# A change to a kernel

A Trainium2 kernel in raw Bass. Each change is traced through the code before it is run; then its result is given, and at the end why.

## The inputs

From the reference program:

~~~python
D_MODEL = 2048
BATCH = 1
SEQ = 256
DEPTH = 1
CHUNK = 64
Q_BLOCK = 128
HEAD_DIM = 128
D_MIX = D_MODEL
D_SB = D_MIX // 2
D_CH = D_MIX - D_SB
N_HEADS_SB = D_SB // HEAD_DIM
N_HEADS_CH = D_CH // HEAD_DIM
LEFT_CHUNKS = 8
BAND = LEFT_CHUNKS + 1
REL_CLIP = 256
N_REL = REL_CLIP + CHUNK
D_IN = 4 * D_SB + 4 * D_CH
NORM_EPS = 1e-6
NEG_BIG = -1e30
MLA_NOPE = 128
MLA_ROPE = 64
MLA_V = 128
MLA_HEADS = D_MODEL // MLA_V
MLA_Q_RANK = 768
MLA_KV_RANK = 512
MLA_QK = MLA_NOPE + MLA_ROPE
ROPE_THETA = 10000.0
SWA_HEAD_DIM = 64
SWA_HEADS = D_MODEL // SWA_HEAD_DIM
SWA_KV_HEADS = 4
SWA_GROUP = SWA_HEADS // SWA_KV_HEADS
WINDOW = 128
BLOCK = 128
REL_BUCKETS = 32
REL_MAX_DIST = 128
D_FF = 5632
CONV_WIDTH = 3
EPS = 1e-6
NEG = -1e30
MLA_IN = MLA_Q_RANK + MLA_KV_RANK + MLA_ROPE
SWA_Q = SWA_HEADS * SWA_HEAD_DIM
SWA_KV = SWA_KV_HEADS * SWA_HEAD_DIM
N_BRANCH = 2
IN_COLS = MLA_IN + SWA_Q + 2 * SWA_KV + N_BRANCH * D_MODEL
_drawn_inputs = setup_inputs
def setup_inputs(seed=0):
    out = dict(first_inputs(seed))
    for name, value in second_inputs(seed + 1).items():
        if name != "x":
            out[name + "_2"] = value
    return out
def setup_inputs(seed=0):
    import zlib
    import numpy as np
    out = dict(_drawn_inputs(seed))
    spreads = {}
    factors = {'norm_g': 6.122,
     'q_norm_g': 8.0,
     'k_norm_g': 8.0,
     'rel_bias': 8.0,
     'g_q_lat_2': 50.392,
     'g_kv_lat_2': 23.096,
     'sinks_2': 56.128,
     'conv_b_2': 200.0,
     'c_2': 3.509,
     'w_ada_2': 3.298,
     'b_ada_2': 8.0,
     'g_pre_mix_2': 8.0,
     'g_post_mix_2': 8.0,
     'w_in_2': 4.818,
     'w_uq_2': 5.144,
     'w_ukv_2': 4.839,
     'rel_bias_2': 44.38,
     'w_o_2': 4.82,
     'g_pre_ffn_2': 8.0,
     'g_post_ffn_2': 8.0,
     'w_up_2': 4.689,
     'conv_w_2': 4.679,
     'w_down_2': 4.686}
    for name, (base, spread) in spreads.items():
        noise = np.random.default_rng([zlib.crc32(name.encode()), seed]).standard_normal(out[name].shape)
        drawn = base * np.exp(spread * noise) if base else spread * noise
        out[name] = __import__('jax').numpy.asarray(drawn.astype(out[name].dtype))
    for name, factor in factors.items():
        out[name] = (out[name] * factor).astype(out[name].dtype)
    return out
~~~

## The kernel

This version passes the check below. Parts that the changes do not touch are left out, as marked.

~~~python
from contextlib import ExitStack, contextmanager
import numpy as np
import concourse.bass as bass
from concourse import mybir
F32 = mybir.dt.float32
F32R = mybir.dt.float32r
BF16 = mybir.dt.bfloat16
ALU = mybir.AluOpType
ACT = mybir.ActivationFunctionType
AX = mybir.AxisListType
ds = bass.ds
P = 128
SEQ = 256
ST = SEQ // P
D = 2048
KT = D // P
PANEL = 512
SLOTS = KT // 2
AHEAD = 3
RING = 4
# ... lines 21 to 27 left out
MLA_H, ROPE, Q_RANK, KV_RANK = 16, 64, 768, 512
QT, VT = Q_RANK // P, KV_RANK // P
# ... lines 30 to 39 left out
SH1, SC1, GT1, SH2, SC2, GT2 = range(6)
class Tally:
    def __init__(self, eng, credits):
        self.eng, self.credits = eng, credits
# ... lines 44 to 47 left out
        if self.i is not None and key in self.stride:
# ... lines 49 to 52 left out
    def ready(self, sem, k=1):
        return self._next(("ready", sem.name), k) + self.credits.get(sem.name, 0)
    def free(self, sem, k=1):
        return self._next(("free", sem.name), k)
    def skip(self, sem, k=1, what="ready"):
# ... lines 58 to 64 left out
        before = dict(self.count)
# ... lines 66 to 74 left out
def block_kernel(nc, x, norm_g, w_in, q_norm_g, k_norm_g, rel_bias, w_out, c_2, w_ada_2, b_ada_2,
# ... lines 76 to 79 left out
    with ctx:
        def sb(name, shape, dt=F32):
            return ctx.enter_context(nc.sbuf_tensor(name, shape, dt))
        semaphores = {}
        credits = {"chunk_used": RING, "acc_free0": 1, "acc_free1": 1,
                   "ada_done": 2, "qk_transposed": 1, "qkT_full": 1, "scores_done": 1, "s_read": 1,
# ... lines 86 to 89 left out
        def sem(name):
            s = ctx.enter_context(nc.semaphore(name))
            semaphores[name] = s
            return s
# ... lines 94 to 98 left out
        latT_hi = sb("latT_hi", [P, QT + VT, SEQ], F32R)
        latT_lo = sb("latT_lo", [P, QT + VT, SEQ], F32R)
# ... lines 101 to 104 left out
        X = rows(0, D)
        QKV_B = rows(0, 3 * N_B * HD)
        QKV_A = rows(6144, 3 * N_A * HD)
        ADA_1 = arena[:, 12288:12288 + 2 * D]
        ADA_SC2 = arena[:, 16384:16384 + D]
        PARAM = arena[:, 16384:16384 + 768].rearrange("p (t n) -> p t n", t=6)
        QN_T = arena[:, 0:MLA_H * SEQ]
        QR = rows(4096, MLA_H * ROPE)
# ... lines 113 to 118 stand in the diff
        X_SQ = arena[:, 6144:6144 + 1024]
        MIX = rows(4096, D)
        G_MIX = arena[:, 8192:8192 + D]
        G_FFN = arena[:, 4096:4096 + D]
        H_FFN = rows(6144, D)
        YT = arena[:, 6144:6144 + FT * SEQ].rearrange("p (f t) -> p f t", f=FT)
        JUNK = arena[:, 10240:10240 + 8 * PANEL].rearrange("p (b n) -> p b n", b=8)
        B_MIX = arena[:, 4096:4096 + D]
        ADA_GT1 = arena[:, 6144:6144 + D]
        ADA_SH2 = [arena[:, at:at + D] for at in (14336, 10240)]
        ADA_GT2 = arena[:, 17408:17408 + D]
# ... lines 130 to 141 left out
        tri = sb("tri", [P, P])
        minus1 = sb("minus1", [P, P])
# ... lines 144 to 149 stand in the diff
        gains = sb("gains", [P, 4, KT])
        zero_c = sb("zero_c", [P, 1])
# ... lines 152 to 163 left out
        PS = ctx.enter_context(nc.psum_tensor("PS", [P, 8, 512], F32))
# ... lines 165 to 181 left out
        x1_dram = nc.dram_tensor("x1_rows", (SEQ, D), F32, kind="Internal").ap()
# ... lines 183 to 191 left out
        ada_done = sem("ada_done")
# ... lines 193 to 205 left out
        var_ready, std_ready = sem("var_ready"), sem("std_ready")
# ... lines 207 to 212 stand in the diff
        scores_done, s_read, nm_full = sem("scores_done"), sem("s_read"), sem("nm_full")
# ... lines 214 to 225 left out
        k_acc, k_out, v_acc, v_out = sem("k_acc"), sem("k_out"), sem("v_acc"), sem("v_out")
# ... lines 227 to 235 left out
        def give(eng, *names):
            for name in names:
                eng.nop().then_inc(semaphores[name], credits[name])
# ... lines 239 to 260 left out
        X_PIECES = ((0, 256), (256, 512), (512, 1024), (1024, 1536), (1536, D))
# ... lines 262 to 265 left out
        B_SPREAD = 4
# ... lines 267 to 279 left out
        def _(sp):
# ... lines 281 to 296 left out
            def load_ada(row, c0):
                j = n_ada[0] % 2
                n_ada[0] += 1
                sp.wait_ge(ada_done, T.free(ada_done))
                sp.dma_start(ada_raw[:, j, :], w_ada_2[0, ds(row, P), ds(c0, 1024)]).then_inc(ada_landed[j], 16)
# ... lines 302 to 309 left out
            def panels(n, w, c0, following, beside=None, block=lambda j: j, **strides):
                strides = dict(ready_lo_ready=8, **strides)
                if n > 1:
                    with T.loop(n - 1, **strides) as i:
                        panel(w, i * PANEL + c0, lambda j: load_chunk(w, block(j), i * PANEL + (c0 + PANEL)),
                              None if beside is None else lambda slot: beside(i, slot), block=block)
                last = c0 + PANEL * (n - 1)
                panel(w, last, following, None if beside is None else lambda slot: beside(n - 1, slot), block=block)
# ... lines 318 to 327 left out
            def g1_ada(kt0):
                def beside(i, slot):
                    if slot % 2 == 0:
                        load_ada(i * P + kt0 * P, (SH1, SC1)[slot // 4] * D + 1024 * (slot // 2 % 2))
                return beside
# ... lines 333 to 344 left out
            def first_ada(slot):
                if slot in (0, 1, 3, 4):
                    load_ada(0, 1024 * (slot - slot // 3))
# ... lines 348 to 353 left out
            def ada_piece(part, kt0, last=None):
                def beside(i, slot):
                    if last is not None and i is last:
                        slot = {5: 6, 6: 7}.get(slot, slot)
                    if slot % 2 == 0:
                        load_ada(i * (2 * P) + (kt0 + slot // 4) * P, part * D + 1024 * (slot // 2 % 2))
                return beside
# ... lines 361 to 368 left out
            def load_ukv(j):
                load(w_ukv_2[0, P * (j % VT):P * (j % VT + 1), 1024 * (j // VT):1024 * (j // VT + 1)])
# ... lines 371 to 382 stand in the diff
            panels(4, W_IN2, C_G + D, upto(W_O, 0), ada_piece(GT1, 8), free_ada_done=4)
            def load_up(j, c0):
                src = w_up_2[0, 4 * P * (j // 2):4 * P * (j // 2 + 1), ds(c0 + (j % 2) * FF, 2 * P)]
                load(src.rearrange("(k p) n -> p k n", p=P))
            def load_down(kt, half):
                load(w_down_2[0, ds(kt * P, P), 1024 * half:1024 * (half + 1)])
            def sh2_beside(p):
                def beside(slot):
                    if slot in O_PIECES[p]:
                        kt, half = late_piece(p, slot)
                        load_ada(kt * P, SH2 * D + 1024 * half)
                return beside
            for p in range(4):
                panel(W_O, PANEL * p, upto(W_O, PANEL * (p + 1)) if p < 3 else lambda j: load_up(j, 0), sh2_beside(p))
            def up_panel(p, kt=None, last=False):
                for slot in range(SLOTS):
# ... lines 399 to 404 left out
                    if kt is not None and slot in (1, 5):
                        load_ada(kt * P, GT2 * D + 1024 * (slot // 4))
# ... lines 407 to 412 left out
            with T.loop(FT // 2 - 2, ready_lo_ready=4) as i:
                for j in range(2):
                    for half in range(2):
                        load_down(i * 2 + (2 + j), half)
            for half in range(2):
                for j in range(2):
                    load_down(FT - 2 + j, half)
            for k, (s, b) in enumerate(FINAL_ORDER):
                cols = slice(PANEL * b, PANEL * (b + 1))
# ... lines 422 to 425 left out
                sp.dma_start(out[0, s * P:(s + 1) * P, cols], X[:, s, cols]).then_inc(stored, 16)
            sp.wait_ge(stored, 16 * 4 * ST)
        @block.gpsimd
        def _(pool):
            T = Tally(pool, credits)
# ... lines 431 to 468 left out
            pool.wait_ge(acc_free[1], credits["acc_free1"] + 9)
            pool.wait_ge(qk_transposed, credits["qk_transposed"] + N_B)
# ... lines 471 to 476 left out
            pool.wait_ge(s_read, credits["s_read"] + N_B)
# ... lines 478 to 481 left out
            def rope(dst, src, heads, done):
# ... lines 483 to 491 left out
                nc.gpsimd.tensor_tensor(dst[:, :, 0:w], dst[:, :, 0:w], tmp_r[:, :, 0:w], ALU.add).then_inc(done, 1)
            T.skip(pool_step, 15)
            pool.wait_ge(mod_ready, 2)
            nc.gpsimd.memset(ADA_SH2[0], 0.0).then_inc(acc_zeroed, 1)
# ... lines 496 to 503 left out
            pool.wait_ge(acc_free[1], credits["acc_free1"] + 16 + 4 + 3)
# ... lines 505 to 522 left out
            pool.wait_ge(o_ready, credits["o_ready"] + N_B + MLA_H // 2)
            nc.gpsimd.memset(ADA_GT1, 0.0).then_inc(acc_zeroed, 1)
# ... lines 525 to 532 left out
            pool.wait_ge(acc_free[1], credits["acc_free1"] + 16 + 4 + 4 + 1)
# ... lines 534 to 542 left out
            pool.wait_ge(s_read, credits["s_read"] + N_B + MLA_H)
# ... lines 544 to 550 left out
            pool.wait_ge(o_ready, credits["o_ready"] + N_B + MLA_H)
            nc.gpsimd.memset(ADA_SH2[1], 0.0).then_inc(acc_zeroed, 1)
            nc.gpsimd.dma_start(G_MIX, bass.AP(g_post_mix_2.tensor, 0, [[0, P], [1, D]])).then_inc(row_landed, 16)
            pool.wait_ge(x_saved, 32)
            pool.wait_ge(gates_used, credits["gates_used"] + 4 + 4 + 4)
            nc.gpsimd.dma_start(B_MIX, bass.AP(b_ada_2.tensor, GT1 * D, [[0, P], [1, D]])).then_inc(row_landed, 16)
# ... lines 557 to 559 left out
            nc.gpsimd.memset(ADA_GT2, 0.0).then_inc(acc_zeroed, 1)
            pool.wait_ge(acc_zeroed, 6)
            nc.gpsimd.dma_start(ADA_GT2[0:1, :], b_ada_2[:, GT2 * D:(GT2 + 1) * D]).then_inc(ffn_row_landed, 16)
            pool.wait_ge(rows_ready, 8)
            nc.gpsimd.dma_start(G_FFN, bass.AP(g_post_ffn_2.tensor, 0, [[0, P], [1, D]])).then_inc(ffn_row_landed, 16)
        @block.scalar
        def _(act):
            T = Tally(act, credits)
            n = [0]
            def split(width=PANEL):
# ... lines 570 to 573 left out
                nc.scalar.activation(part_of(w_hi, m, width), part_of(raw, m, width), ACT.Copy).then_inc(hi_ready, 1)
# ... lines 575 to 589 left out
            def columns_hi(j, dst, gain=None, shift=None, banks=B_T):
                act.wait_ge(rows_T, T.ready(rows_T))
                bank = PS[:, banks + j % 4, :]
# ... lines 593 to 619 left out
            def after_T(kind, j=0):
                act.wait_ge(qk_transposed, T.ready(qk_transposed))
                act.wait_ge(scores_done, T.free(scores_done))
                if kind == "mla":
                    T.skip(scores_done, 1, "free")
                    nc.scalar.activation(qrT, PS[:, B_S1, 0:SEQ], ACT.Copy).then_inc(qkT_full, 1)
# ... lines 626 to 661 left out
            def sb_T():
# ... lines 663 to 665 left out
                nc.scalar.activation(qkT[:, SEQ:], PS[:, B_T, SEQ:], ACT.Copy).then_inc(sb_qkT, 1)
# ... lines 667 to 707 left out
            def x_square(s, half):
                for j in range(3 + 2 * half):
                    act.wait_ge(x_landed[j], 16)
                nc.scalar.activation(X_SQ, X[:, s, 1024 * half:1024 * (half + 1)], ACT.Square,
                                     accum_out=squares[:, 2 * s + half:2 * s + half + 1]).then_inc(act_step, 1)
# ... lines 713 to 781 left out
            def panel(start=None, before=None, func=None, gates=GATES[1], ahead=0, more=0):
                for slot in range(SLOTS):
                    if slot >= ahead:
                        split()
                    if func is not None and slot == (SLOTS - 1 if start else SLOTS - 2):
                        table_for(func)
                    if slot == SLOTS - 1 and func is not None:
                        gate(func, gates, inv_x if func == ACT.Silu else None)
                        for _ in range(more):
                            split()
# ... lines 792 to 797 stand in the diff
                        split()
                    if slot >= SLOTS - EARLY:
                        columns_hi(slot - (SLOTS - EARLY), aT_hi, banks=B_ROT)
                    if slot == SLOTS - 2:
                        table_for(func)
                    if slot == SLOTS - 1:
# ... lines 804 to 814 stand in the diff
                panel(start, before, ACT.Silu, GATES[0], ahead=int(p > 0), more=1)
            turning_panel(ACT.Silu, GATES[0], ahead=1)
# ... lines 817 to 822 left out
            turned_panel(None)
# ... lines 824 to 830 left out
            def last_x1_square(s):
                act.wait_ge(acc_free[s], T.ready(acc_free[s]))
                square(X[:, s, 3 * PANEL:D], squares[:, 3 + 4 * s:4 + 4 * s], X_SQ)
# ... lines 834 to 857 left out
            for slot in range(SLOTS):
                if slot == SLOTS - 1:
                    for s in range(ST):
                        products(s)
                        nc.scalar.activation(KR[:, s, :], PS[:, s, LAT - 2 * PANEL - ROPE:LAT - 2 * PANEL], ACT.Copy)
                        nc.scalar.activation(LATR[:, s, 2 * PANEL:LAT], PS[:, s, 0:LAT - 2 * PANEL], ACT.Copy)\
# ... lines 864 to 872 left out
            for e in range(2):
                part = slice(ROPE * e, ROPE * (e + 1))
# ... lines 875 to 877 left out
            for g in range(4):
                for k in range(QT):
                    if k == QT - 1:
                        for a in range(2):
                            act.wait_ge(q_acc, 2 * g + a + 1)
                            nc.scalar.activation(QN_T[:, 1024 * g + PANEL * a:1024 * g + PANEL * (a + 1)], PS[:, a, :],
                                                 ACT.Copy).then_inc(q_out, 1)
                        act.wait_ge(chunk_used, T.ready(chunk_used, QT))
                        nc.scalar.activation(QR[:, :, SEQ * g:SEQ * (g + 1)], PS[:, 2, :].rearrange("p (s n) -> p s n", s=ST),
                                             ACT.Copy).then_inc(q_out, 1)
                    split(lat_width(4 * SLOTS + AHEAD + QT * g + k))
                    if g == 0 and k < 4:
                        part, s = divmod(k, ST)
                        act.wait_ge(acc_free[s], 1 + 16 + 4 + 3)
                        square(LATR[:, s, 0:Q_RANK] if part == 0 else LATR[:, s, Q_RANK:Q_RANK + KV_RANK],
# ... lines 893 to 897 left out
            for g in range(4):
                for k in range(VT):
                    if k == VT - 1:
                        for s in range(ST):
# ... lines 902 to 905 left out
                            nc.scalar.activation(V[:, s, PANEL * g:PANEL * (g + 1)], PS[:, 2 + s, :], ACT.Copy,
                                                 scale=stat[:, 12 + s:13 + s]).then_inc(v_out, 1)
# ... lines 908 to 931 left out
                    act.wait_ge(acc_free[s], 1 + N_PANELS - 4 + p + 1)
                    square(MIX[:, s, PANEL * p:PANEL * (p + 1)], sums[:, 8 * s + 4 + p:8 * s + 5 + p], SQ)
# ... lines 934 to 940 stand in the diff
                    split()
                mix_squares(p)
                split()
                gained_squares(p)
            seam_4 = (GROUPS, T_SEAM_4, lambda k: gains[:, 1, k:k + 1], lambda k: mod[:, SH2, k:k + 1], B_UP1)
# ... lines 946 to 968 left out
            def cross(b, bank, parts=(0, 1)):
                if b == 0 and 1 in parts:
                    act.wait_ge(chunk_used, T.ready(chunk_used, SLOTS))
                for k in parts:
                    last = nc.scalar.activation(halves[b][k], PS[:, bank + 2 * k, SEQ:2 * SEQ], ACT.Copy)
# ... lines 974 to 985 left out
            def y_split(kt, slot):
                nc.scalar.activation(aT_hi[:, slot, :], YT[:, ds(kt, 1), :].rearrange("p a t -> p (a t)"),
                                     ACT.Copy).then_inc(y_hi, 1)
# ... lines 989 to 994 stand in the diff
                        cross(slot, (0 if odd else B_UP1) + slot)
# ... lines 996 to 999 left out
                    if last and slot == 6:
                        act.wait_ge(spread_done, 3)
                        nc.scalar.activation(ADA_GT2, PS[:, 0:4, :].rearrange("p b n -> p (b n)"), ACT.Copy)\
# ... lines 1003 to 1016 left out
            for b in range(2):
                taps(42 + b, b, credits["conv_sum"] + FT + 2)
# ... lines 1019 to 1023 left out
            act.wait_ge(y_done, credits["y_done"] + FT)
# ... lines 1025 to 1044 left out
            for k, (s, b) in enumerate(BY_PE):
                act.wait_ge(fin_sum, k + 1)
                nc.scalar.activation(X[:, s, PANEL * b:PANEL * (b + 1)], PS[:, 4 * s + b, :],
                                     ACT.Copy).then_inc(fin_act, 1)
        @block.vector
        def _(dve):
            T = Tally(dve, credits)
            n = [0]
            def split(width=PANEL):
# ... lines 1054 to 1056 left out
                nc.vector.tensor_tensor(part_of(w_lo, m, width), part_of(raw, m, width),
                                        part_of(w_hi, m, width).bitcast(F32), ALU.subtract).then_inc(lo_ready, 1)
# ... lines 1059 to 1093 left out
            def ada(acc, half, kt):
                j = n_ada[0] % 2
                n_ada[0] += 1
                dve.wait_ge(ada_landed[j], T.ready(ada_landed[j], 16))
                part = acc[:, 1024 * half:1024 * (half + 1)]
                dve.wait_ge(ada_done, T.ready(ada_done, 0))
                nc.vector.scalar_tensor_tensor(out=part, in0=ada_raw[:, j, :], scalar=silu_c[:, ds(kt, 1)],
                                               in1=part, op0=ALU.mult, op1=ALU.add).then_inc(ada_done, 1)
                T.skip(ada_done)
# ... lines 1103 to 1136 left out
            def row_mean(at, first, parts):
# ... lines 1138 to 1140 left out
                nc.vector.tensor_scalar(v, v, 1.0 / D, EPS, ALU.mult, ALU.add).then_inc(std_ready, 1)
# ... lines 1142 to 1147 left out
            def columns_lo(j, dst, hi, gain=None, banks=B_T):
                dve.wait_ge(aT_hi_ready, T.ready(aT_hi_ready))
                bank = PS[:, banks + j % 4, :]
# ... lines 1151 to 1158 left out
                nc.vector.tensor_tensor(dst[:, 2 * j:2 * j + 2, :], bank.rearrange("p (k t) -> p k t", k=2),
                                        hi[:, 2 * j:2 * j + 2, :].bitcast(F32), ALU.subtract).then_inc(aT_ready, 1)
# ... lines 1161 to 1164 left out
            def turned_panel(beside, out):
                for slot in range(SLOTS):
                    if slot == SLOTS - 1:
                        out()
                    split()
                    for j in LATE_COLUMNS[slot]:
                        columns_lo(j, aT_lo, aT_hi, banks=B_ROT)
                    beside(slot)
# ... lines 1173 to 1176 left out
            def split_unit(u, units=UNITS):
# ... lines 1178 to 1183 left out
                nc.vector.tensor_tensor(lo, whole, hi.bitcast(F32), ALU.subtract).then_inc(aT_ready, 1)
# ... lines 1185 to 1372 left out
            dve.wait_ge(gates_used, credits["gates_used"] + 4)
# ... lines 1374 to 1376 left out
            def add_out(c0, bank=0, rows=range(ST)):
                dve.wait_ge(x_again, 32)
                for s in rows:
                    products(s)
                    nc.vector.tensor_tensor(X[:, s, ds(c0, PANEL)], X[:, s, ds(c0, PANEL)], PS[:, bank + s, :],
                                            ALU.add).then_inc(acc_free[s], 1)
            turned_panel(lambda slot: ada_piece(ADA_SC2, 0, slot, 0), lambda: add_out(0, 2))
# ... lines 1384 to 1424 left out
            for slot in range(SLOTS):
# ... lines 1426 to 1428 left out
                if 1 <= slot <= 5:
                    columns_lo(slot - 1, latT_lo, latT_hi, lambda k: col[:, C_QLAT + k:C_QLAT + k + 1])
            T.skip(acc_ready, 4)
            T.skip(chunk_used, 4 * SLOTS)
# ... lines 1433 to 1440 stand in the diff
                    inverse_rms(2, 2 * ST)
                    link(nc.vector.tensor_scalar(stat[:, 10:12], stat[:, 10:12], float((HD + ROPE) ** -0.5), None, ALU.mult))
# ... lines 1443 to 1456 left out
            for g in range(4):
                for k in range(VT):
                    if k == VT - 1:
                        for a in range(2):
# ... lines 1461 to 1463 left out
                                last = nc.vector.tensor_tensor(KN_T[:, at:at + SEQ], PS[:, a, SEQ * e:SEQ * (e + 1)], kv_inv,
                                                               ALU.mult)
# ... lines 1466 to 1473 stand in the diff
                nc.vector.tensor_scalar(minus_sink[:, t, :], sink[:], -1.0, None, ALU.mult)
            dve.wait_ge(mask_ready, 2)
            HEADS4 = dict(ready_scores_done=4, free_p_transposed=4, ready_s_read=4, ready_p_done=4, ready_o_ready=4)
            def panel(p, start, before, out, acc=None):
                for slot in range(SLOTS):
                    split()
                    if acc is not None:
                        ada_piece(acc, p, slot, 0)
# ... lines 1482 to 1484 left out
                if acc is not None:
# ... lines 1486 to 1502 left out
            panel(0, ("swa", 0), ("mla", 3), gate_mla, ADA_GT1)
            with T.loop(3, **OUTP, **HEADS4, ready_win_landed0=32, ready_win_landed1=32, ready_bias_used=4,
                        ready_acc_free0=1, ready_acc_free1=1, ready_dve_step=8) as i:
                panel(i + 1, ("swa", i + 1), ("swa", i), gate_mla, ADA_GT1)
            dve.wait_ge(acc_zeroed, 4)
            def gate_swa(p):
                for s in range(ST):
                    gated(s)
                    o = QS[:, s, ds(p * PANEL, PANEL)]
                    link(nc.vector.tensor_tensor(o, o, GATES[1][:, s, :], ALU.mult))
# ... lines 1513 to 1518 stand in the diff
                    ada_piece(ADA_GT1, p, slot, 8)
# ... lines 1520 to 1527 left out
            dve.wait_ge(gates_used, credits["gates_used"] + 4 + 4 + 4)
            nc.vector.nop().then_inc(rows_ready, 2)
            def sh2_piece(p, slot):
                if slot in O_PIECES[p]:
                    kt, half = late_piece(p, slot)
# ... lines 1533 to 1538 stand in the diff
                    dve.wait_ge(spread_done, half + 1)
                    dve.wait_ge(row_landed, 32)
                    nc.vector.tensor_tensor(B_MIX[:, cols], PS[:, B_SPREAD:B_SPREAD + 2, :].rearrange("p b n -> p (b n)"),
                                            B_MIX[:, cols], ALU.add).then_inc(g_read, 1)
                    dve.wait_ge(g_read, half + 1)
                    link(nc.vector.tensor_tensor(G_MIX[:, cols], B_MIX[:, cols], G_MIX[:, cols], ALU.mult))
            def o_out(i, rows=range(ST)):
                cols = slice(PANEL * i, PANEL * (i + 1))
                for s in rows:
                    gated(s, squares=True)
                    nc.vector.tensor_tensor(MIX[:, s, cols], PS[:, 2 * ((i + 1) % 2) + s, :], G_MIX[:, cols],
                                            ALU.mult).then_inc(acc_free[s], 1)
            def dots(p, rows=range(ST)):
                cols = slice(PANEL * p, PANEL * (p + 1))
                for s in rows:
                    dve.wait_ge(acc_free[s], 1 + N_PANELS - 4 + p + 1)
                    link(nc.vector.scalar_tensor_tensor(out=DOT, in0=MIX[:, s, cols], scalar=2.0 / D, in1=X[:, s, cols],
# ... lines 1556 to 1558 left out
            turned_panel(o_slot, lambda: o_out(0))
# ... lines 1560 to 1570 left out
            def residual(s, *quarters):
                for q in quarters:
                    cols = slice(PANEL * q, PANEL * (q + 1))
                    nc.vector.scalar_tensor_tensor(out=X[:, s, cols], in0=MIX[:, s, cols], scalar=stat[:, 8 + s:9 + s],
                                                   in1=X[:, s, cols], op0=ALU.mult, op1=ALU.add).then_inc(x2_ready, 1)
            def mean_of_sum(s):
                dve.wait_ge(var_ready, T.ready(var_ready))
                inv, v = stat[:, 8 + s:9 + s], stat[:, 2 + s:3 + s]
                cross_sum, square_sum, part = smx[:, 4:5], smx[:, 5:6], smx[:, 6:7]
                nc.vector.tensor_scalar(part, inv, 1.0 / D, None, ALU.mult)
                link(nc.vector.tensor_reduce(smx[:, 4:6], sums[:, 8 * s:8 * s + 8].rearrange("p (q j) -> p q j", q=2),
                                             AX.X, ALU.add))
                link(nc.vector.scalar_tensor_tensor(out=part, in0=square_sum, scalar=part, in1=cross_sum,
                                                    op0=ALU.mult, op1=ALU.add))
                nc.vector.scalar_tensor_tensor(out=v, in0=part, scalar=inv, in1=stat[:, 6 + s:7 + s],
# ... lines 1586 to 1603 left out
            mod_columns(SH2)
# ... lines 1605 to 1616 left out
            def up_sums(b, bank, parts=(0, 1)):
                dve.wait_ge(conv_b, T.ready(conv_b))
                for k in parts:
                    last = nc.vector.tensor_tensor(halves[b][k], PS[:, bank + 2 * k, 0:SEQ], halves[b][k], ALU.add)
# ... lines 1621 to 1636 left out
            def y_split(kt, slot):
                dve.wait_ge(y_hi, T.ready(y_hi))
                nc.vector.tensor_tensor(aT_lo[:, slot, :], YT[:, ds(kt, 1), :].rearrange("p a t -> p (a t)"),
                                        aT_hi[:, slot, :].bitcast(F32), ALU.subtract).then_inc(y_ready, 1)
# ... lines 1641 to 1646 stand in the diff
                    if last and slot == 7:
                        for b in range(2):
# ... lines 1649 to 1655 left out
                    if slot in (0, 7) and kt is not None:
                        ada(ADA_GT2, slot // 7, kt)
# ... lines 1658 to 1679 left out
            dve.wait_ge(y_done, credits["y_done"] + FT)
# ... lines 1681 to 1686 left out
            link(nc.vector.tensor_tensor(G_FFN, ADA_GT2, G_FFN, ALU.mult))
# ... lines 1688 to 1704 left out
            def mean_square(s):
# ... lines 1706 to 1708 left out
                nc.vector.tensor_scalar(v, v, 1.0 / D, EPS, ALU.mult, ALU.add).then_inc(std_ready, 1)
            def final(s, b):
                cols = slice(PANEL * b, PANEL * (b + 1))
                nc.vector.scalar_tensor_tensor(out=X[:, s, cols], in0=H_FFN[:, s, cols], scalar=stat[:, 8 + s:9 + s],
                                               in1=X[:, s, cols], op0=ALU.mult, op1=ALU.add).then_inc(fin_ready, 1)
# ... lines 1714 to 1733 left out
        def _(pe):
# ... lines 1735 to 1743 left out
            def chunk(slot, kts, a_hi=None, a_lo=None, width=PANEL, k0=0, bank=0, wait=True):
# ... lines 1745 to 1760 left out
            def row_by_row(slots, bank, ahead_of_last=None):
                at = [(n[0] + j) % RING for j in range(len(slots))]
                n[0] += len(slots)
                for s in range(ST):
                    for slot, m in zip(slots, at):
# ... lines 1766 to 1771 left out
                        for k in range(2):
                            kt = 2 * slot + k
                            mm = three(PS[:, bank + s, :], aT_hi[:, kt, s * P:(s + 1) * P], aT_lo[:, kt, s * P:(s + 1) * P],
# ... lines 1775 to 1779 left out
            def keep_busy(n, bank):
                for _ in range(n):
                    pe.transpose(PS[:, bank, 0:P], ident[:], ident[:])
            def transpose_group(j, src, scale=None, banks=B_T):
                for k in range(2):
                    for s in range(ST):
                        dst = PS[:, banks + j % 4, SEQ * k + P * s:SEQ * k + P * (s + 1)]
                        if scale is None:
# ... lines 1788 to 1815 left out
            def turned_panel(src, step):
                base = T.ready(aT_ready, 8) - 8
                for slot in range(SLOTS):
                    pe.wait_ge(aT_ready, base + slot + 1)
                    step(slot, lambda n: pe.wait_ge(aT_ready, base + n))
                    if slot in (2, 3):
# ... lines 1822 to 1831 stand in the diff
                    tr = pe.transpose(PS[:, bank + k // 4, P * (k % 4):P * (k % 4 + 1)], acc[:, P * k:P * (k + 1)],
                                      ident[:])
                tr.then_inc(ada_cols, 1)
            def ada_reduce(acc):
                for k in range(KT):
                    mm = pe.matmul(PS[:, B_MOD, ADA_W * k:ADA_W * (k + 1)], acc[:, P * k:P * (k + 1)], ones[:, 0:ADA_W],
# ... lines 1838 to 1962 left out
            pe.wait_ge(o_done, credits["o_done"] + N_B)
# ... lines 1964 to 1967 left out
            def panel(start=None, before=None, columns_read=None):
                for slot in range(SLOTS):
# ... lines 1970 to 1975 stand in the diff
                        else:
                            head_O(h[0], values(*h), *((2, SWA_D) if h[0] == "swa" else ()))
# ... lines 1978 to 1993 left out
            turning_panel(gated_heads, credits["gates_used"] + 3)
            turned_panel(gated_heads, lambda slot, columns: chunk(slot, KT, bank=2, wait=False))
            for s in range(ST):
                T.skip(acc_free[s], 1, "free")
            pe.wait_ge(ada_done, credits["ada_done"] + 64)
            ada_transpose(ADA_1[:, 0:D], B_ROT)
# ... lines 2000 to 2002 left out
            ada_transpose(ADA_1[:, D:2 * D], B_ROT)
# ... lines 2004 to 2060 left out
            def rows_of(dst, s, m, cols, kt, first, last):
                w_h, w_l = [t[:, m, 0:cols[0] * 4].rearrange("p (h n) -> p h n", h=4)[:, :, cols[1]:cols[0]]
                            for t in (w_hi, w_lo)]
                own = slice(P * s, P * (s + 1))
                for j, (l, r) in enumerate(((latT_hi, w_h), (latT_hi, w_l), (latT_lo, w_h))):
# ... lines 2066 to 2068 left out
            for g in range(4):
                for kt in range(QT):
# ... lines 2071 to 2085 left out
                    if (g, kt) == (0, 1):
                        pe.wait_ge(kr_ready, 1)
                        pe.wait_ge(ada_done, credits["ada_done"] + 64 + 32)
                        ada_transpose(ADA_SC2, B_UP1)
                    if (g, kt) == (1, 1):
                        pe.wait_ge(kv_diag, 1)
                        for s in range(ST):
                            mm = pe.matmul(PS[:, 3, P * s:P * (s + 1)], ones[:], diag[:, s, :], start=True, stop=True)
                        mm.then_inc(kv_spread, 1)
            pe.wait_ge(kv_inv_ready, 1)
            for g in range(4):
                for kt in range(VT):
# ... lines 2098 to 2100 left out
                    if first and g == 2:
                        pe.wait_ge(mod_ready, 4)
                        pe.wait_ge(ada_done, credits["ada_done"] + 64 + 32 + 16)
                        ada_transpose(ADA_SH2[0], B_UP1)
# ... lines 2105 to 2111 left out
                    for s in range(ST):
                        if first:
                            pe.wait_ge(v_out, 2 * g + s - 1) if g else pe.wait_ge(q_out, 12)
                        mm = rows_of(PS[:, 2 + s, :], s, m, (2 * HD, HD), QT + kt, first, last)
                        if last and s == 0:
                            mm.then_inc(v_acc, 1)
                    mm.then_inc(chunk_used, 1)
# ... lines 2119 to 2125 stand in the diff
            panel(("swa", 0), ("mla", 3))
            with T.loop(3, **PE_PANEL, **HEADS4) as i:
# ... lines 2128 to 2133 left out
            turning_panel(gated_rows, credits["gates_used"] + 4 + 4 + 3)
            def o_step(slot, columns):
                chunk(slot, KT, bank=2, wait=False)
                if slot == 2:
# ... lines 2138 to 2147 stand in the diff
                    chunk(slot, KT, bank=2 * ((p + 1) % 2))
            for slot in range(SKEW):
                chunk(slot, KT)
            row_by_row(range(SKEW, SLOTS), 0)
            pe.wait_ge(ada_done, credits["ada_done"] + 64 + 96)
            pe.wait_ge(acc_free[1], 1 + N_PANELS - 1)
            ada_reduce(ADA_SH2[1])
            def up_views(m):
                return [t[:, m, :].rearrange("p (k n) -> p k n", k=4) for t in (w_hi, w_lo)]
            def up_chunk(slot, odd, columns=None):
# ... lines 2158 to 2161 left out
                bank = (B_UP1 if odd else 0) + 2 * (slot % 2)
                kt = 4 * (slot // 2)
                def wide(e, k):
                    pe.matmul(PS[:, bank + e, :], wh[:, k, P * e:P * (e + 1)], aT[:, kt + k, :, :], start=kt + k == 0,
                              stop=False)
                def narrow(e, k):
                    return pe.matmul(PS[:, bank + e, 0:SEQ], wl[:, k, P * e:P * (e + 1)], aT[:, kt + k, 0, :],
# ... lines 2169 to 2172 left out
                for k in range(4):
                    if columns is not None and k % 2 == 0:
# ... lines 2175 to 2202 left out
                    for slot in range(SLOTS):
                        up_chunk(slot, odd)
# ... lines 2205 to 2213 stand in the diff
                    mm = three(PS[:, 4 * s + 2 * half + c, :], aT_hi[:, j, s * P:(s + 1) * P],
                               aT_lo[:, j, s * P:(s + 1) * P], w_hi[:, at, cols], w_lo[:, at, cols], first, last)
# ... lines 2216 to 2224 left out
            for s in range(ST):
                if s == 1:
                    pe.wait_ge(conv_sum, credits["conv_sum"] + FT + 2)
                for j in range(2):
                    if s == 0:
                        pe.wait_ge(y_ready, T.ready(y_ready))
                    for half in range(2):
                        if s == 0:
                            pe.wait_ge(lo_ready, T.ready(lo_ready))
                        down(2 + j, at[2 * j + half], s, half, j == 0, False, used=s == 1)
            with T.loop(FT // 2 - 2, ready_y_ready=2, ready_lo_ready=4) as i:
                for j in range(2):
                    pe.wait_ge(y_ready, T.ready(y_ready))
                    at = taken(2)
                    for s in range(ST):
                        for half in range(2):
                            if s == 0:
                                pe.wait_ge(lo_ready, T.ready(lo_ready))
                            down(j, at[half], s, half, False, False, used=s == 1)
            at = taken(4)
            for s in range(ST):
                for half in range(2):
                    for j in range(2):
                        if s == 0 and half == 0:
# ... lines 2249 to 2251 left out
                        down((0, 3)[j], at[2 * half + j], s, half, False, j == 1)
# ... lines 2253 to 2295 left out
~~~

## The check

Each version is built for the chip and then run in the instruction-level simulator with its race detector on. The run must end, and the outputs must be finite and agree with the reference within bounds. A version can fail by a data race, a semaphore race, a deadlock, NaN or inf, wrong values, a read of memory that it has not written, or a refusal by the build. The simulator fills memory that was never written with NaN and refuses most reads of bytes that still belong to an earlier tile.

## Change 1, to the kernel above

~~~diff
--- before.py
+++ after.py
@@ -113,6 +113,7 @@
         KN_T = arena[:, 6144:6144 + MLA_H * SEQ]
         V = rows(10240, MLA_H * HD)
         LATR = rows(6144, LAT)
+        GT_HI, GT_LO = [t[:, :, :].rearrange("p k t -> p (k t)")[:, 0:D] for t in (latT_hi, latT_lo)]
         QS = rows(14336, SWA_H * SWA_D)
         KVS = rows(18432, 2 * SWA_G * SWA_D)
         KR = rows(19456, ROPE)
@@ -144,6 +145,7 @@
         below = sb("below", [P, P])
         neg_b = sb("neg_b", [P, P], BF16)
         ones = sb("ones", [P, P])
+        ones_r = sb("ones_r", [P, P], F32R)
         col = sb("col", [P, 6 * P])
         mod = sb("mod", [P, 6, KT])
         silu_c = sb("silu_c", [P, KT])
@@ -207,6 +209,7 @@
         x2_ready = sem("x2_ready")
         rows_ready = sem("rows_ready")
         rows_T = sem("rows_T")
+        gt_hi, gt_lo, ones_ready = sem("gt_hi"), sem("gt_lo"), sem("ones_ready")
         aT_hi_ready, aT_ready = sem("aT_hi_ready"), sem("aT_ready")
         scaled_ready = sem("scaled_ready")
         stage_full, qk_transposed, qkT_full = sem("stage_full"), sem("qk_transposed"), sem("qkT_full")
@@ -371,12 +374,10 @@
             panels(1, W_IN2, C_KVS, load_uq, lambda i, slot: ada_piece(SC2, 14)(i, slot))
             for j in range(N_UQ):
                 load_uq(j + RING) if j + RING < N_UQ else load_ukv(j + RING - N_UQ)
-                if j % 2 == 0:
-                    load_ada(j // 4 * P, SH2 * D + 1024 * (j // 2 % 2))
+                if j % 3 < 2:
+                    load_ada((j // 3) * P, SH2 * D + 1024 * (j % 3))
             for j in range(N_UKV):
                 load_ukv(j + RING) if j + RING < N_UKV else load_chunk(W_IN2, j + RING - N_UKV, LAT)
-                if j in (0, 2, 4, 6):
-                    load_ada((12 + j // 2) // 2 * P, SH2 * D + 1024 * (j // 2 % 2))
             C_G = C_KVS + 2 * SWA_G * SWA_D
             panels(4, W_IN2, LAT, upto(W_IN2, C_G))
             panels(4, W_IN2, C_G, upto(W_IN2, C_G + D), ada_piece(GT1, 0), free_ada_done=4)
@@ -792,6 +793,10 @@
                         if func == ACT.Silu:
                             nc.scalar.preload_act_table_set("natural_log_exp_and_others")
                     heads(slot, start, before)
+            def gate_hi(acc, half, done):
+                cols = slice(1024 * half, 1024 * (half + 1))
+                act.wait_ge(ada_done, done)
+                nc.scalar.activation(GT_HI[:, cols], acc[:, cols], ACT.Copy).then_inc(gt_hi, 1)
             def turning_panel(func, gates, ahead=0):
                 for slot in range(SLOTS):
                     if slot >= ahead:
@@ -804,11 +809,12 @@
                         gate(func, gates, inv_x if func == ACT.Silu else None)
                         if func == ACT.Silu:
                             nc.scalar.preload_act_table_set("natural_log_exp_and_others")
-            def turned_panel(out):
+            def turned_panel(out, beside=lambda slot: None):
                 for slot in range(SLOTS):
                     if slot == SLOTS - 1 and out is not None:
                         out()
                     split()
+                    beside(slot)
                     for j in LATE_COLUMNS[slot]:
                         columns_hi(j, aT_hi, banks=B_ROT)
             for p, (start, before) in enumerate(((("sb", 0), None), (("sb", 1), ("sb", 0)), (None, ("sb", 1)))):
@@ -934,7 +940,9 @@
             def first_squares():
                 nc.scalar.preload_act_table_set("natural_log_exp_and_others")
                 mix_squares(0)
-            turned_panel(first_squares)
+            nc.scalar.activation(ones_r[:], ones[:], ACT.Copy).then_inc(ones_ready, 1)
+            turned_panel(first_squares, lambda slot: slot < 2 and
+                         gate_hi(ADA_GT1, slot, credits["ada_done"] + 64 + 32 + 16 + 32))
             gained_squares(0)
             for p in range(1, 3):
                 for slot in range(SLOTS - 1):
@@ -989,6 +997,8 @@
             def up_panel(before, odd, last=False):
                 for slot in range(SLOTS):
                     split()
+                    if last and slot < 2:
+                        gate_hi(ADA_GT2, slot, credits["ada_done"] + 64 + 96 + 32)
                     if slot in (2, 3):
                         taps(before + slot - 2, slot - 2)
                     if slot < 2:
@@ -1433,8 +1443,8 @@
             dve.wait_ge(acc_zeroed, 3)
             for j in range(N_UQ):
                 split(lat_width(4 * SLOTS + AHEAD + j))
-                if j % 2 == 0:
-                    ada(ADA_SH2[0], j // 2 % 2, j // 4)
+                if j % 3 < 2:
+                    ada(ADA_SH2[0], j % 3, j // 3)
                 if j == 3:
                     mean(2, [Q_RANK, KV_RANK])
                 if j == 4:
@@ -1466,8 +1476,6 @@
                             last.then_inc(k_out, 1)
                     split()
                     j = VT * g + k
-                    if j in (0, 2, 4, 6):
-                        ada(ADA_SH2[0], j // 2 % 2, (12 + j // 2) // 2)
                     if j == 9:
                         mod_sums(SH2, B_UP1)
             for t in range(ST):
@@ -1513,6 +1521,11 @@
                     o = o.rearrange("p (h n) -> p h n", h=4)
                     last = nc.vector.tensor_tensor(o, o, QO(s, p), ALU.add)
                 last.then_inc(gates_used, 1)
+            def gate_lo(acc, half, n):
+                cols = slice(1024 * half, 1024 * (half + 1))
+                dve.wait_ge(gt_hi, n + half + 1)
+                nc.vector.tensor_tensor(GT_LO[:, cols], acc[:, cols], GT_HI[:, cols].bitcast(F32), ALU.subtract)\
+                    .then_inc(gt_lo, 1)
             def gates_panel(p, before=None, last=False):
                 for slot in range(SLOTS):
                     split()
@@ -1533,6 +1546,8 @@
                     ada(ADA_SH2[1], half, kt)
             def o_slot(slot):
                 sh2_piece(0, slot)
+                if slot < 2:
+                    gate_lo(ADA_GT1, slot, 0)
                 if slot in (3, 6):
                     half = slot // 6
                     cols = slice(1024 * half, 1024 * (half + 1))
@@ -1641,6 +1656,8 @@
             def up_panel(before, odd, kt=None, last=False):
                 for slot in range(SLOTS):
                     split()
+                    if last and slot < 2:
+                        gate_lo(ADA_GT2, slot, 2)
                     if last and slot == 6:
                         for b in range(2):
                             y_split(b, b + 2)
@@ -1822,10 +1839,11 @@
                         if slot == 2:
                             pe.wait_ge(rows_ready, T.ready(rows_ready, 2))
                         transpose_group(slot + 4, src, banks=B_ROT)
-            def spread(acc, bank, parts):
+            def spread(bank, parts):
                 for b, part in enumerate(parts):
-                    mm = pe.matmul(PS[:, bank + b, :], ones[:], acc[:, PANEL * part:PANEL * (part + 1)], start=True,
-                                   stop=True)
+                    for half in (GT_HI, GT_LO):
+                        mm = pe.matmul(PS[:, bank + b, :], ones_r[:], half[:, PANEL * part:PANEL * (part + 1)],
+                                       start=half is GT_HI, stop=half is GT_LO)
                 mm.then_inc(spread_done, 1)
             def ada_transpose(acc, bank):
                 for k in range(KT):
@@ -1970,6 +1988,7 @@
                     chunk(slot, KT)
                     if columns_read is not None and slot == 0:
                         pe.wait_ge(mod_ready, columns_read)
+                        pe.wait_ge(v_out, 8)
                     if h := due(slot, 4, start, before):
                         if h[0] == "sb":
                             sb_O(h[1] * 4 + h[2])
@@ -2119,7 +2138,6 @@
             HEADS4 = dict(ready_stage_full=4, free_qkT_full=4, ready_qkT_full=4, free_s_read=4,
                           ready_p_done=4, free_pT_full=4, ready_pT_full=4, free_o_done=4)
             pe.wait_ge(k_out, 8)
-            pe.wait_ge(v_out, 8)
             panel(("mla", 0), columns_read=6)
             for i in range(3):
                 panel(("mla", i + 1), ("mla", i))
@@ -2138,10 +2156,12 @@
                     columns(EARLY)
                 if slot in (2, 5):
                     if slot == 2:
-                        pe.wait_ge(ada_done, credits["ada_done"] + 64 + 32 + 16 + 32)
+                        pe.wait_ge(ones_ready, 1)
+                        pe.wait_ge(gt_lo, 1)
                     else:
+                        pe.wait_ge(gt_lo, 2)
                         pe.wait_ge(g_read, 1)
-                    spread(ADA_GT1, B_SPREAD, (0, 1) if slot == 2 else (2, 3))
+                    spread(B_SPREAD, (0, 1) if slot == 2 else (2, 3))
             turned_panel(gated_rows, o_step)
             for p in range(1, 3):
                 for slot in range(SLOTS):
@@ -2205,9 +2225,9 @@
             for slot in range(SLOTS):
                 up_chunk(slot, True)
                 if slot == 4:
-                    pe.wait_ge(ada_done, credits["ada_done"] + 64 + 96 + 32)
+                    pe.wait_ge(gt_lo, 4)
                     pe.wait_ge(conv_sum, credits["conv_sum"] + FT - 2)
-                    spread(ADA_GT2, 0, range(4))
+                    spread(0, range(4))
             def down(j, at, s, half, first, last, used=False):
                 for c in range(2):
                     cols = slice(PANEL * c, PANEL * (c + 1))
~~~

### Trace

1. Hunks in order.
- Views `GT_HI`, `GT_LO`: columns 0:2048 of `latT_hi`, `latT_lo`.
- `ones_r`, [P, P] F32R, 512 bytes per partition.
- Semaphores `gt_hi`, `gt_lo`, `ones_ready`.
- SP: the SH2 loads for kt 0..7 move wholly into the `N_UQ` loop.
- ACT: `gate_hi`; a `beside` argument for `turned_panel`; the `ones_r` write; GT1 halves at slots 0 and 1; GT2 halves in the last up panel.
- DVE: SH2 `ada` calls follow the new cadence; `gate_lo` for GT1 and GT2.
- PE: `spread` uses two F32R matmuls per bank; the `v_out` wait moves after the first chunk of the first MLA panel; the `ada_done` waits before spreads become `gt_lo` waits.

2. View shape and dtype. `latT_hi` is [P, QT + VT, SEQ] = [P, 10, 256], or 2560 columns; `(k t)` is contiguous and 0:2048 fits. Both matmul operands are now F32R. Each output is [128, 512] fp32, exactly one 2 KiB bank. The total SBUF size cannot be formed from the printed lines; growth is 512 bytes.

3. SH2 cadence. Four q groups with QT = 6 make 24 chunks. The old even j gave 12 loads, kt 0..5, then four ukv loads gave kt 6 and 7. Now j = 0, 1 give kt 0 halves 0, 1; j = 3, 4 give kt 1; j = 12, 13 give kt 4; j = 21, 22 give kt 7. That is 16 loads. DVE calls `ada(ADA_SH2[0], j % 3, j // 3)` for the same j, so data, parity of `ada_raw` and column half agree. PE still waits for 64 + 32 + 16 at ukv g == 2, and `mod_sums` follows at j == 9. The sequence of (kt, half) is unchanged.

4. Can the denser cadence block? SP at j loads chunk j + 4 after DVE's split of chunk j, then loads ada j. DVE needs it after its split in trip j. The load at j = 1 needs DVE's split of chunk 1, which precedes that ada in either lead. The later one at j = 2 in the old code already required DVE's split of chunk 2. At j = 3 the load needs DVE's split of chunk 3, and the `mean` comes after the ada of that trip. The two-buffer wait for load n needs ada n - 2: load 2 at j = 3 needs the one from j = 0. No printed edge closes a cycle; lines 1443 to 1456 and 2071 to 2085 are hidden.

5. Moved `v_out` wait. ACT reads `PS[:, 2 + s, :]` for V; DVE reads banks 0 and 1 for K. The panel's first statement is `chunk(slot, KT)` with default `bank=0`, whose results occupy banks 0 and 1, and `pe.wait_ge(k_out, 8)` remains in front. `v_out` rises twice for each of four groups, so 8 means every V copy is done. It is met at slot 0 before any head, score or V read on PE. The other MLA calls of `panel` come after in PE order. No bank 2 or 3 write precedes it.

6. Who last read latT before ACT overwrites it? The last readers are the uq/ukv matmuls, in `columns_pair` and `rows_of`. `gate_hi` comes many panels later, after ACT has waited for later PE products. The Trainium skill, on TensorE, states that matmuls start and complete in program order, so those later products cover the earlier reads. Whether a hidden alias uses latT between is not shown; no printed line reads or writes it there.

7. GT1 source. `gate_hi(ADA_GT1, slot, credits + 144)`: 64 for SH1/SC1, 32 SC2, 16 SH2[0], 32 for GT1 (16 kt times two halves). So all GT1 additions are complete before ACT reads. DVE reads the accumulator it wrote itself: is the same-engine read stale? The Trainium skill's VectorE page warns that order alone does not make that safe. Here DVE waits for `gt_hi >= n + half + 1`, and ACT raised it only after `ada_done` reached 144 plus credits; each addition's completion is covered.

8. Counts. ACT raises `gt_hi` to 1, 2 for GT1 and 3, 4 for GT2. DVE waits 1, 2 with n = 0 and 3, 4 with n = 2, and raises `gt_lo` likewise. PE waits 1 before parts (0, 1), columns 0:1024; 2 before (2, 3); 4 before `range(4)`. Each semaphore has one incrementing engine. The `gt_lo` wait covers the high half too, since DVE read it after `gt_hi`.

9. Can the GT1 handshake hang? ACT slot 0: split, gate 0, then late columns. DVE slot 0: split, late columns, `sh2_piece`, gate 0. PE slot 2: chunk, `columns(EARLY)`, then `gt_lo` 1. A cycle would need DVE slot 0 to want a column that PE transposes only after step 2, namely group 6. `LATE_COLUMNS` is left out. DVE already waits for the slot 2 spread in its slot 3, and PE's wait for `gt_lo` 1 places that spread after DVE slot 0. Column groups 6 and 7 go out after steps 2 and 3, and nothing printed asks for them in slot 0. The second half is only needed at PE slot 5. The final GT1 loads belong to the preceding panel and do not depend on `gate_hi`.

10. Overwrite of ADA_GT1 (6144:8192). MIX is 4096:8192 and its s = 1 row starts at 6144. `o_out(0)` runs at slot 7 on DVE, after gate reads at slots 0 and 1 and after waits on `spread_done`. ACT's reads are finished by `gt_hi`, which DVE waited on. PE no longer reads ADA_GT1. The second-half spread still has `g_read >= 1`, keeping banks 4 and 5 from being overwritten before DVE reads them.

11. `ones_r`. ACT copies `ones` just before `turned_panel`; `ones` was filled in a hidden early line and PE had used it for the earlier `kv_spread` matmuls, ahead of later PE increments that ACT waited for. PE waits `ones_ready` before its first use. The second spread is later on PE, so covered.

12. GT2. The target 64 + 96 + 32 = 192 includes every SH2, GT1 and GT2 addition. Would the last DVE up panel itself supply some at slot 0 or 7? If it did, `gate_lo` at slot 0 would hang. In the old code, ACT slot 6 of the last panel waits `spread_done` 3, whose spread waited for all 192. An ada at DVE slot 7 would follow DVE's `split` of that slot, which needs ACT's split at its slot 7, after that wait. With 22 panels for 16 kt the last panel needs no kt, and one kt drives both slots. The calls are hidden, but the evidence places all additions earlier.

13. GT2 waits and overwrite. ACT and DVE both meet the gate right after `split` at slots 0 and 1, while PE needs it at slot 4. ACT replaces ADA_GT2 at slot 6 after `spread_done` 3, which follows `gt_lo` 4, hence DVE's reads. GT_HI's earlier readers, the GT1 spreads and DVE's `gate_lo` for GT1, ended by `spread_done` 2, long before.

14. Arithmetic of `spread`. For each bank the high half has `start=True` and the low half `stop=True`; `half is GT_HI` compares the same object. The start clears the bits of its own bank only, and each group is closed before the next b. The multiplier is 1.0, exact in F32R, and high plus low keeps the split precision. `range(4)` gives banks 0..3 as before, after the same `conv_sum` wait. One increment per call keeps `spread_done` at 1, 2, 3.

15. Weighing. No printed fault was met. The riskiest new access is the latT reuse with DVE's read of its own accumulator; `dve.wait_ge(gt_hi, n + half + 1)` closes the latter, and `pe.wait_ge(gt_lo, ...)` closes the PE read. Remaining doubt is with hidden late-column slots, hidden up-panel calls and space. The forecast is a pass.

Verdict before the run: it passes the check (chance of passing: 84 in 100).

### Result

The version passed the check.

## Why change 1 passed

A near version deadlocked:

~~~text
DeadlockException: Deadlock detected!
simulate(): machine quiescent with 41 timeline(s) still parked — deadlock:
  core 0 I-10596: parked on SemWait { wait: SyncWait { sync_type: semaphore, id: 105, ant_name: Some("lo_ready"), wait_mode: sem_ge_imm, wait_value: Some(214), wait_reg: None }, receive_overhead_ns: 29 }
  core 0 I-106
~~~

From that version to this one:

~~~diff
--- before.py
+++ after.py
@@ -1444,6 +1444,6 @@
             for j in range(N_UQ):
                 split(lat_width(4 * SLOTS + AHEAD + j))
-                if j % 2 == 0:
-                    ada(ADA_SH2[0], j // 2 % 2, j // 4)
+                if j % 3 < 2:
+                    ada(ADA_SH2[0], j % 3, j // 3)
                 if j == 3:
                     mean(2, [Q_RANK, KV_RANK])
~~~

The point on which the two versions differ is the SH2 prefetch through the two `ada_raw` buffers. SP and DVE now share one cadence: `if j % 3 < 2:`, with 16 pieces in 24 trips. Load n waits for piece n - 2. DVE consumes that piece three trips before the trip at which SP loads n, and the chunks DVE needs for it are already issued.

The near version kept `if j % 2 == 0:` on DVE, so piece n was consumed at trip 2n, while SP loaded it at about 1.5n. Load 11 comes at SP j = 16 and waits for piece 9, which DVE consumes at trip 18. The split in trip 18 takes uq chunk 18 + `AHEAD` = 21. SP has issued only up to 16 + `RING` = 20, so SP and DVE wait on each other.

The message fits: 16 + 4 + 4 panels of 8 chunks come first, 192 in all, and chunk 21 is the 22nd uq chunk, so it raises `lo_ready` to 214, the value waited for. That the parked instruction is PE's wait is likely, since the message names no engine. Even without this cycle, only 12 SH2 pieces would precede the wait for 64 + 32 + 16 (not run).

The rule comes from the code: the DVE trip that frees a buffer may come at most `RING` - `AHEAD` = 1 trip after the SP trip whose load waits for that buffer; here it came two trips after.

On a chip. No chip run of this version is shown, and a pass in the simulator leaves that open.

The trace in hindsight. The forecast was right. Step 3 decided it: producer and consumer use the same j, half and kt, 16 pieces in all. Step 4 states the right dependence, "needs ada n - 2", but works only the first trips. The near version would block at load 11, so a middle trip was the one to run. Steps 6, 11 and 12 rest partly on left-out lines, and step 4 leaves its own open. The pass settles the late-column slots, the timing of the GT2 additions, the SBUF space and the `latT` reuse for this simulator check. Step 15 ranked the `latT` reuse above the cadence, where the neighbouring run failed.

To carry over. When prefetch loads are moved to a new cadence, compute for a middle and a late trip which consumer trip frees the buffer, and whether the weight chunks that trip needs are issued before the blocked load.
